# A change to a kernel

A Trainium2 kernel in Tile for eight cores. Each change is traced through the code before it is run; then its result is given, and at the end why.

## The inputs

From the reference program:

~~~python
D_MODEL = 2048
BATCH = 1
SEQ = 256
DEPTH = 1
N_HEADS = 16
HEAD_DIM = 128
D_LIN = N_HEADS * HEAD_DIM
CONV_QKV = 4
CHUNK = 64
POOL_WINDOWS = (2, 4, 8, 16)
N_POOL_GROUPS = len(POOL_WINDOWS)
D_POOL = D_MODEL
POOL_GROUP_DIM = D_POOL // N_POOL_GROUPS
D_FF = 5632
CONV_FFN = 3
EPS = 1e-6
D_IN_PROJ = 4 * D_LIN + 2 * N_HEADS + D_POOL + 2 * D_MODEL
kernel_name = "hybrid_gdn_pool_convglu_trunk"
_drawn_inputs = setup_float32
def setup_float32(seed: int = 0) -> dict:
    key = jax.random.key(0)
    ks = jax.random.split(key, 20)
    f32 = jnp.float32
    def nrm(k, shape, scale):
        return jax.random.normal(k, shape, f32) * scale
    def gain(k, shape):
        return 1.0 + 0.02 * jax.random.normal(k, shape, f32)
    x = jax.random.normal(ks[0], (BATCH, SEQ, D_MODEL), f32)
    a_init = jax.random.uniform(ks[4], (DEPTH, N_HEADS), f32, 1.0, 16.0)
    dt = jnp.exp(jax.random.uniform(ks[5], (DEPTH, N_HEADS), f32, np.log(1e-3), np.log(1e-1)))
    dt_bias = dt + jnp.log(-jnp.expm1(-dt))
    return {
        "x": x,
        "norm_mix_w": gain(ks[1], (DEPTH, D_MODEL)),
        "w_in": nrm(ks[2], (DEPTH, D_MODEL, D_IN_PROJ), D_MODEL ** -0.5),
        "conv_qkv_w": nrm(ks[3], (DEPTH, CONV_QKV, 3 * D_LIN), CONV_QKV ** -0.5),
        "a_log": jnp.log(a_init),
        "dt_bias": dt_bias,
        "gdn_norm_w": gain(ks[6], (DEPTH, HEAD_DIM)),
        "pool_w": nrm(ks[7], (DEPTH, N_POOL_GROUPS, POOL_GROUP_DIM, POOL_GROUP_DIM), POOL_GROUP_DIM ** -0.5),
        "pool_scale": gain(ks[8], (DEPTH, D_POOL)),
        "w_out": nrm(ks[9], (DEPTH, D_MODEL, D_MODEL), D_MODEL ** -0.5),
        "norm_ffn_w": gain(ks[10], (DEPTH, D_MODEL)),
        "w_up": nrm(ks[11], (DEPTH, D_MODEL, 2 * D_FF), D_MODEL ** -0.5),
        "conv_ffn_w": nrm(ks[12], (DEPTH, CONV_FFN, D_FF), CONV_FFN ** -0.5),
        "conv_ffn_b": nrm(ks[13], (DEPTH, D_FF), 0.02),
        "w_down": nrm(ks[14], (DEPTH, D_FF, D_MODEL), D_FF ** -0.5),
        "norm_final_w": gain(ks[15], (D_MODEL,)),
    }
def setup_float32(seed=0):
    import zlib
    import numpy as np
    out = dict(_drawn_inputs(seed))
    spreads = {}
    factors = {'norm_mix_w': 3.73,
     'gdn_norm_w': 26.761,
     'pool_scale': 22.147,
     'norm_ffn_w': 15.191,
     'conv_ffn_b': 21.378,
     'norm_final_w': 7.545}
    for name, (base, spread) in spreads.items():
        noise = np.random.default_rng([zlib.crc32(name.encode()), seed]).standard_normal(out[name].shape)
        drawn = base * np.exp(spread * noise) if base else spread * noise
        out[name] = __import__('jax').numpy.asarray(drawn.astype(out[name].dtype))
    for name, factor in factors.items():
        out[name] = (out[name] * factor).astype(out[name].dtype)
    return out
def setup_inputs():
    return {k: jnp.asarray(v).astype(jnp.bfloat16) for k, v in setup_float32(0).items()}
~~~

## The kernel

This version passes the check below. Parts that the changes do not touch are left out, as marked.

~~~python
import numpy as np
import ml_dtypes
import concourse.bass as bass
from concourse import mybir
AL = mybir.AluOpType
AF = mybir.ActivationFunctionType
BF = mybir.dt.bfloat16
F32 = mybir.dt.float32
I32 = mybir.dt.int32
EPS = 1e-6
G8 = [list(range(8))]
AX8 = ("core_a", "core_b", "hbm")
NL = (1, 2, 4, 8, 16, 32, 64)
def input_shard_spec():
    return {
        "a_log": (None, AX8),
        "dt_bias": (None, AX8),
        "pool_w": (None, ("core_a", "core_b"), None, "hbm"),
        "pool_scale": (None, AX8),
        "w_out": (None, None, AX8),
        "norm_ffn_w": (None, AX8),
        "conv_ffn_w": (None, None, AX8),
# ... lines 23 to 29 left out
    def negmask(s):
        bi, bj = i[:, None] // s, i[None, :] // s
        return -((bi % 2 == 1) & (bj == bi - 1)).astype(np.float32)
# ... lines 33 to 48 left out
def kernel(tc, ins, outs):
    nc = tc.nc
    V, S, P, T, SY = nc.vector, nc.scalar, nc.gpsimd, nc.tensor, nc.sync
    id_np, cb_np, pm_np = _tables()
    id_d = nc.inline_tensor(id_np, "idtab")
    cb_d = nc.inline_tensor(cb_np, "cbtab")
    pm_d = nc.inline_tensor(pm_np, "pmtab")
    x = ins["x"][0]
    w_in = ins["w_in"][0]
    w_up = ins["w_up"][0]
    with (
        tc.sbuf_pool(name="wt", bufs=1) as wp,
        tc.sbuf_pool(name="sb", bufs=1) as sb,
        tc.psum_pool(name="ps", bufs=1) as pp,
    ):
        def pj(shape, dt=F32, name="pj"):
            return pp.tile(shape, dt, name=name, tag="pj", bufs=3)
        def ch(shape, dt=F32, name="ch"):
            return pp.tile(shape, dt, name=name, tag="ch", bufs=3)
        def gd(shape, dt=F32, name="gd"):
            return pp.tile(shape, dt, name=name, tag="gd", bufs=2)
        xt = [sb.tile([128, 2048], BF, name=f"xt{b}", tag="b4", bufs=7) for b in range(2)]
        idt = sb.tile([128, 384], BF, name="idt")
        ident, triu, ones = idt[:, 0:128], idt[:, 128:256], idt[:, 256:384]
        triuE = idt[:, 128:384]
        nwr = sb.tile([16, 128], BF, name="nwr")
        rows = sb.tile([5, 128], BF, name="rows")
        adt = sb.tile([128, 4], BF, name="adt")
        cwr = sb.tile([4, 3, 256], BF, name="cwr", tag="rw")
        SY.dma_start(out=idt[:], in_=id_d[:, :])
        S.dma_start(out=nwr[:], in_=ins["norm_mix_w"][0].rearrange("(k p) -> k p", p=128))
        for b in range(2):
            for hh, q in ((0, SY), (1, S)):
                q.dma_start(out=xt[b][:, hh * 1024:(hh + 1) * 1024], in_=x[b * 128:(b + 1) * 128, hh * 1024:(hh + 1) * 1024])
        S.preload_act_table_set("natural_log_exp_and_others")
        zt = sb.tile([128, 128], BF, name="zt")
        V.memset(zt[:], 0.0)
        warm = pp.tile([128, 128], F32, name="warm", tag="gd", bufs=2)
        for i in range(32):
            T.matmul(warm[:], lhsT=zt[:], rhs=zt[:], start=True, stop=True)
        pid = SY.partition_id()
        pid_p = P.partition_id()
        def arena(name, n, tag):
            return wp.tile([128, n], BF, name=name, tag=tag)
        def view(t, off, c, k=16):
            return t[:, off:off + k * c].rearrange("p (k c) -> p k c", c=c)
        arA = arena("arA", 12288, "A")
        arB = arena("arB", 4096, "B")
        arC = arena("arC", 16384, "C")
        arG = arena("arG", 12288, "G")
        arE = arena("arE", 8192, "E")
        arK = arena("arK", 3976, "K")
        nmt = arK[:, 3080:3976].rearrange("p (l c) -> p l c", l=7)
        WINDOW = 4
        flight = []
        def bulk(out, in_):
            d = SY.dma_start(out=out, in_=in_)
            if len(flight) >= WINDOW:
                tc.add_manual_dep(d.ins, flight[-WINDOW].ins.name, mybir.DependencyInfo(mybir.DependencyClass.Sync, mybir.DependencyReason.DATA), reason="window")
            flight.append(d)
        def wload(t, src, off, width, pieces, dma=None):
            n = 16 // pieces
            for i in range(pieces):
                (dma or SY.dma_start)(
                    out=t[:, i * n:(i + 1) * n, 0:width],
                    in_=src[i * n * 128:(i + 1) * n * 128, off].rearrange("(k p) c -> p k c", p=128),
                )
        def wseg(t, slot, off, pieces=4):
            v = view(t, slot * 4096, 256)
            wload(v, w_in, bass.ds(off, 256), 256, pieces)
            return v
        cb = arK[:, 512:640]
        SY.dma_start(out=cb, in_=cb_d[:, :])
        wk = wseg(arA, 0, pid * 256 + 2048)
        SY.dma_start(out=cwr[:], in_=ins["conv_qkv_w"][0].rearrange("t (s r) -> t s r", s=3)[:, :, bass.ds(pid * 256, 256)])
        wba = view(arK, 0, 32)
        SY.dma_start(out=wba, in_=w_in[:, 8192:8224].rearrange("(k p) c -> p k c", p=128))
        SY.dma_start(out=adt[:, 0:2], in_=ins["a_log"][0:1, :].to_broadcast([128, 2]))
        SY.dma_start(out=adt[:, 2:4], in_=ins["dt_bias"][0:1, :].to_broadcast([128, 2]))
        wpp = wseg(arA, 1, pid * 256 + 8224)
        pmt = arK[:, 640:1026]
        SY.dma_start(out=pmt, in_=pm_d[bass.ds(pid, 1), :, :].rearrange("o p c -> (o p) c"))
        wq = wseg(arA, 2, pid * 256)
        wv = wseg(arB, 0, pid * 256 + 4096)
        SY.dma_start(out=rows[0:2, :], in_=ins["norm_ffn_w"][0].rearrange("(k p) -> k p", p=128))
        SY.dma_start(out=rows[2:4, :], in_=ins["pool_scale"][0].rearrange("(k p) -> k p", p=128))
        SY.dma_start(out=rows[4:5, :], in_=ins["gdn_norm_w"][:, :])
        plw = view(arK, 1544, 256, 4)
        SY.dma_start(out=plw, in_=ins["pool_w"][0, 0].rearrange("(k p) c -> p k c", p=128))
        wz = wseg(arC, 0, pid * 256 + 6144)
        wga = wseg(arC, 1, pid * 256 + 10272)
        wgb = wseg(arC, 2, pid * 256 + 12320)
        xo = view(arK, 2568, 256, 2)
        fwr = sb.tile([4, 704], BF, name="fwr", tag="rw")
        SY.dma_start(out=fwr[0:3, :], in_=ins["conv_ffn_w"][0])
        SY.dma_start(out=fwr[3:4, :], in_=ins["conv_ffn_b"][:, :])
        fnw = sb.tile([128, 256], BF, name="fnw")
        SY.dma_start(out=fnw[:], in_=ins["norm_final_w"][:].rearrange("(o f) -> o f", o=1).to_broadcast([128, 256]))
        wo = view(arC, 12288, 256)
        wload(wo, ins["w_out"][0], slice(0, 256), 256, 4)
        wg = view(arG, 0, 768)
        wload(wg, w_up, bass.ds(pid * 704, 704), 704, 16, dma=bulk)
        late = {}
        def load_up():
            t = arena("aru", 12288, "A")
            late["u"] = view(t, 0, 704)
            wload(late["u"], w_up, bass.ds(pid * 704 + 5632, 704), 704, 16, dma=bulk)
        def load_down():
# ... lines 157 to 160 left out
            P.tensor_copy(out=late["d"][0][0:1, 0:5:4, 0:1], in_=xall[0][0:1, 0:2, 0:1])
            wd = ins["w_down"][0]
            for i in range(6):
                d = late["d"][i]
                if i < 5:
                    for h in range(2):
                        bulk(d[:, h * 4:h * 4 + 4], wd.rearrange("(r q) c -> q r c", q=704)[i * 128:(i + 1) * 128, h * 4:h * 4 + 4])
                else:
                    for h in range(2):
                        bulk(d[h * 64:(h + 1) * 64], wd.rearrange("(j h q) c -> h q j c", h=2, q=704)[h, 640:704])
        lev = cb[:, 0:128]
        mhalf = sb.tile([128, 1], F32, name="mhalf")
        V.memset(mhalf[:], -0.5)
        onef = sb.tile([8, 1], F32, name="onef")
        V.memset(onef[:], 1.0)
        onec = sb.tile([128, 1], BF, name="onec")
        V.memset(onec[:], 1.0)
        raw = sb.tile([128, 3, 2, 259], BF, name="raw")
        V.memset(raw[:, :, :, 0:3], 0.0)
        gp = sb.tile([128, 6, 258], BF, name="gp")
        V.memset(gp[:, :, 0:2], 0.0)
        def rsqrt(src, n, name):
            a = sb.tile([128, n], I32, name=f"ri_{name}")
            y = sb.tile([128, n], F32, name=f"ry_{name}")
            xh = sb.tile([128, n], F32, name=f"rx_{name}")
            t = sb.tile([128, n], F32, name=f"rt_{name}")
            V.tensor_scalar(out=a[:], in0=src.bitcast(I32), scalar1=1, scalar2=None, op0=AL.logical_shift_right)
            V.tensor_scalar(out=y[:].bitcast(I32), in0=a[:], scalar1=-1, scalar2=0x5F3759DF, op0=AL.mult, op1=AL.add)
            V.tensor_scalar(out=xh[:], in0=src, scalar1=-0.5, scalar2=None, op0=AL.mult)
            for i in range(3):
                V.tensor_tensor(out=t[:], in0=y[:], in1=y[:], op=AL.mult)
                V.tensor_tensor(out=t[:], in0=t[:], in1=xh[:], op=AL.mult)
                V.scalar_tensor_tensor(out=y[:], in0=t[:], scalar=1.5, in1=y[:], op0=AL.add, op1=AL.mult)
            return y
        def rpow(src, n, name):
            y = sb.tile([128, n], F32, name=f"rp_{name}")
            P.tensor_tensor(out=y[:], in0=src, in1=mhalf[:].to_broadcast([128, n]), op=AL.pow)
            return y
        def hilo(src, n, name):
            hl = sb.tile([128, 2, n], BF, name=f"hl_{name}")
            V.tensor_copy(out=hl[:, 0], in_=src)
            V.tensor_tensor(out=hl[:, 1], in0=src, in1=hl[:, 0], op=AL.subtract)
            return hl
        pv = gd([128, 16], BF, name="pv")
        T.transpose(out=pv[:], in_=nwr[:, :], identity=ident[0:16, 0:16])
        nw = sb.tile([128, 16], F32, name="nw")
        V.tensor_copy(out=nw[:], in_=pv[:])
        hT = sb.tile([128, 16, 256], BF, name="hT")
        ss0 = sb.tile([128, 3], F32, name="ss0")
        jx = sb.tile([128, 2048], BF, name="jx", tag="b4", bufs=7)
        ms = sb.tile([128, 2], F32, name="ms0")
        with tc.manual_schedule(engines={mybir.EngineType.Activation, mybir.EngineType.DVE}):
            pid_v = V.partition_id()
            for b in range(2):
                if b == 0:
                    S.activation(out=jx[:], in_=xt[b][:], func=AF.Square, accum_out=ss0[:, b:b + 1])
                bs = slice(b * 128, (b + 1) * 128)
                for g in range(2):
                    pt = (ch if b == 1 and g == 1 else pj)([128, 8, 128], BF, name="pt")
                    for k in range(8):
                        T.transpose(out=pt[:, k, :], in_=xt[b][:, (g * 8 + k) * 128:(g * 8 + k + 1) * 128], identity=ident)
                    if b == 0 or g == 0:
                        V.tensor_tensor(out=hT[:, g * 8:g * 8 + 8, bs], in0=pt[:], in1=nw[:, g * 8:g * 8 + 8].unsqueeze(2).to_broadcast([128, 8, 128]), op=AL.mult)
                    else:
                        for k in range(8):
                            S.activation(out=hT[:, 8 + k, bs], in_=pt[:, k, :], func=AF.Copy, scale=nw[:, 8 + k:9 + k])
            S.activation(out=jx[:, 0:1024], in_=xt[1][:, 0:1024], func=AF.Square, accum_out=ss0[:, 1:2])
            V.tensor_tensor_reduce(out=jx[:, 1024:2048], in0=xt[1][:, 1024:2048], in1=xt[1][:, 1024:2048], scale=1.0, scalar=0.0, op0=AL.mult, op1=AL.add, accum_out=ss0[:, 2:3])
            V.tensor_tensor(out=ss0[:, 1:2], in0=ss0[:, 1:2], in1=ss0[:, 2:3], op=AL.add)
            V.tensor_scalar(out=ms[:], in0=ss0[:, 0:2], scalar1=1.0 / 2048, scalar2=EPS, op0=AL.mult, op1=AL.add)
            for b in range(2):
                V.tensor_copy(out=xo[:, b, :], in_=xt[b][:, bass.ds(pid_v * 256, 256)])
# ... lines 233 to 236 left out
        cwv = sb.tile([128, 24], BF, name="cwv")
        V.tensor_copy(out=cwv[:], in_=pc[:])
        dg = arE[:, 0:3072].rearrange("p (a b) -> p a b", b=128)
        def build_dg(s):
            P.tensor_tensor(
                out=dg[:, s * 8:(s + 1) * 8, :],
                in0=ident.unsqueeze(1).to_broadcast([128, 8, 128]),
                in1=cwv[:, s * 8:(s + 1) * 8].unsqueeze(2).to_broadcast([128, 8, 128]),
                op=AL.mult,
            )
        yqk = arE[:, 3072:4096].rearrange("p (s h t) -> p s h t", s=2, h=2)
        sq = sb.tile([128, 2, 2, 256], BF, name="sq", tag="c2", bufs=2)
        sse = sb.tile([128, 2, 2, 2], F32, name="sse")
        LT = sb.tile([128, 2, 384], BF, name="LT")
        PT = sb.tile([128, 2, 384], BF, name="PT")
        U, X = [None, None], [None, None]
        epsq = sb.tile([128, 2, 2], F32, name="epsq")
        yb = sb.tile([128, 2, 256], BF, name="yb", tag="u1")
        hold = {}
        po = [None, None]
        with tc.manual_schedule(engines={mybir.EngineType.Pool}):
            wsel = sb.tile([128, 16, 4], BF, name="wsel")
            for k in range(2):
                P.tensor_copy(out=wsel[:, :, 2 * k:2 * k + 2], in_=wba[:, :, bass.ds(pid_p * 2 + 16 * k, 2)])
            rstd = rpow(ms[:], 2, "x")
            build_dg(1)
            build_dg(0)
            build_dg(2)
        rhl = hilo(rstd[:], 2, "x")
        rB = sb.tile([128, 256], F32, name="rB")
        rB2 = rB[:].unsqueeze(1).to_broadcast([128, 2, 256])
        def half_mm(wt, b, ps, o):
            for kt in range(16):
                T.matmul(ps[:, o, :], lhsT=wt[:, kt, o * 128:(o + 1) * 128], rhs=hT[:, kt, b * 128:(b + 1) * 128], start=kt == 0, stop=kt == 15)
        def half_post(ps, b, name):
            sc = sb.tile([128, 2, 128], BF, name=f"sc_{name}", tag="sc", bufs=2)
            V.tensor_tensor(out=sc[:], in0=ps[:], in1=rB[:, b * 128:(b + 1) * 128].unsqueeze(1).to_broadcast([128, 2, 128]), op=AL.mult)
            th = sb.tile([128, 2, 128], BF, name=f"th_{name}", tag="tg", bufs=2)
            S.activation(out=th[:], in_=sc[:], func=AF.Tanh, scale=0.5)
            return sc, th
        def gate(wt, b, name, between=None):
            ps = pj([128, 2, 128], name=name)
            half_mm(wt, b, ps, 0)
            if between is not None:
                between()
            half_mm(wt, b, ps, 1)
            return half_post(ps, b, name)
        def gate_z(b, between=None):
            return z_gate(*gate(wz, b, "pz", between))
        def z_post(ps, b):
            return z_gate(*half_post(ps, b, "pz"))
        def z_gate(sc, th):
            zz = sb.tile([128, 2, 128], BF, name="zz", bufs=1)
            V.scalar_tensor_tensor(out=zz[:], in0=th[:], scalar=1.0, in1=sc[:], op0=AL.add, op1=AL.mult)
            return zz
        def gate_a(b, zz, between=None):
            sc, th = gate(wga, b, "pga", between)
            g0 = sb.tile([128, 2, 128], BF, name="g0", bufs=1)
            V.scalar_tensor_tensor(out=g0[:], in0=th[:], scalar=1.0, in1=zz[:], op0=AL.add, op1=AL.mult)
            g1 = sb.tile([128, 2, 128], BF, name=f"g1{b}")
            V.tensor_scalar(out=g1[:], in0=g0[:], scalar1=gw[:], scalar2=None, op0=AL.mult)
            return g1
        def gate_b(b):
            sc, th = gate(wgb, b, "pgb")
            ybg = sb.tile([128, 2, 128], BF, name=f"ybg{b}")
            V.scalar_tensor_tensor(out=ybg[:], in0=th[:], scalar=1.0, in1=yb[:, :, b * 128:(b + 1) * 128], op0=AL.add, op1=AL.mult)
            return ybg
        mixT, xall, rstB, resid, r8 = ([None] * 2 for _ in range(5))
        def onorm(b):
            sso = sb.tile([128, 2], F32, name=f"sso{b}")
            junk = sb.tile([128, 128], BF, name="junk", bufs=2)
            for h in range(2):
                S.activation(out=junk[:], in_=po[b][:, h, :], func=AF.Square, accum_out=sso[:, h:h + 1])
            fo = sb.tile([128, 2], F32, name=f"fo{b}")
            V.scalar_tensor_tensor(out=fo[:], in0=sso[:], scalar=1.0 / 128, in1=epsq[:, b, :], op0=AL.mult, op1=AL.add)
            fr = rpow(fo[:], 2, f"o{b}")
            on = sb.tile([128, 2, 128], BF, name="on", bufs=1)
            for h in range(2):
                S.activation(out=on[:, h, :], in_=po[b][:, h, :], func=AF.Copy, scale=fr[:, h:h + 1])
            return on
        def mix(b, on, g1, ybg):
            pt = gd([128, 2, 128], BF, name="pto")
            for h in range(2):
                T.transpose(out=pt[:, h, :], in_=on[:, h, :], identity=ident)
            m0 = sb.tile([128, 2, 128], BF, name="m0", bufs=1)
            V.tensor_tensor(out=m0[:], in0=pt[:], in1=g1[:], op=AL.mult)
            mx = sb.tile([128, 256], BF, name=f"mx{b}")
            V.tensor_tensor(out=mx[:].rearrange("p (h t) -> p h t", h=2), in0=m0[:], in1=ybg[:], op=AL.add)
            return mx
        def conv_post(s, h, pcv):
            th = sb.tile([128, 256], F32, name="th", tag="f2", bufs=2)
            S.activation(out=th[:], in_=pcv[h][:], func=AF.Tanh, scale=0.5)
            V.scalar_tensor_tensor(out=yqk[:, s, h, :], in0=th[:], scalar=1.0, in1=pcv[h][:], op0=AL.add, op1=AL.mult)
            S.activation(out=sq[:, s, h, :], in_=yqk[:, s, h, :], func=AF.Square)
        def conv_mm(s, h, j, pcv):
            T.matmul(pcv[h][:], lhsT=dg[:, (s * 2 + h) * 4 + j, :], rhs=raw[:, s, h, j:j + 256], start=j == 0, stop=j == 3)
        def norms(s):
            pss = gd([128, 2, 2], name="pss")
            for b in range(2):
                for h in range(2):
                    T.matmul(pss[:, b, h:h + 1], lhsT=sq[:, s, h, b * 128:(b + 1) * 128], rhs=onec[:], start=True, stop=True)
            V.tensor_scalar(out=sse[:, s], in0=pss[:], scalar1=4 * EPS, scalar2=None, op0=AL.add)
        def gram_mm(s, h, pool=gd):
            pg = pool([128, 384], name="pg")
            T.matmul(pg[:, 0:256], lhsT=yqk[:, 1, h, 0:128], rhs=yqk[:, s, h, :], start=True, stop=True)
            T.matmul(pg[:, 256:384], lhsT=yqk[:, 1, h, 128:256], rhs=yqk[:, s, h, 128:256], start=True, stop=True)
            return pg
        def gram_post(h, pg, dst, cj, DT):
            V.scalar_tensor_tensor(out=dst[:, h, 0:256], in0=pg[:, 0:256], scalar=cj[:, 0, h:h + 1], in1=DT[:, h, 0:256], op0=AL.mult, op1=AL.mult)
            return V.scalar_tensor_tensor(out=dst[:, h, 256:384], in0=pg[:, 256:384], scalar=cj[:, 1, h:h + 1], in1=DT[:, h, 256:384], op0=AL.mult, op1=AL.mult)
        def stream():
            ps = pj([128, 2, 256], name="pu")
# ... lines 349 to 352 left out
            u = sb.tile([128, 2, 256], BF, name="u", tag="u1")
            for b in range(2):
                S.activation(out=u[:, b, :], in_=ps[:, b, :], func=AF.Copy, scale=rstd[:, b:b + 1])
            def proj(ps, wt, o):
                for kt in range(16):
                    T.matmul(ps[:, o, :], lhsT=wt[:, kt, o * 128:(o + 1) * 128], rhs=hT[:, kt, :], start=kt == 0, stop=kt == 15)
                    yield
            pq = pj([128, 2, 256], name="pp0")
            yield from proj(pq, wq, 0)
            pld = sb.tile([128, 512], BF, name="pld")
# ... lines 363 to 369 left out
            pall = [sb.tile([128, 8, 256], BF, name=f"pall{m}", tag="b4", bufs=7) for m in range(2)]
# ... lines 371 to 396 left out
            for b in range(2):
                sl = PT[:, :, 256 * b:256 * b + 128]
                P.affine_select(out=sl, in_=sl, pattern=[[0, 2], [1, 128]], compare_op=AL.is_ge, fill=0.0, base=0, channel_multiplier=-1)
            pz = pj([128, 2, 128], name="pz")
            half_mm(wz, 0, pz, 0)
# ... lines 402 to 410 left out
            th = sb.tile([128, 2, 256], F32, name="th", tag="f2", bufs=2)
            S.activation(out=th[:], in_=pcv[:], func=AF.Tanh, scale=0.5)
            yv = sb.tile([128, 2, 256], BF, name="yv")
# ... lines 414 to 419 left out
            psel = sb.tile([128, 2, 2, 256], BF, name="psel", tag="c2", bufs=2)
# ... lines 421 to 428 left out
        st_ = stream()
        def fill(n):
            for _ in range(n):
                if next(st_, 0) == 0:
                    break
        with tc.manual_schedule(engines={mybir.EngineType.PE}):
            ps = [[(pj if b == 0 else ch)([128, 128], name=f"pp1{o}{b}") for b in range(2)] for o in range(2)]
            def k_mm(g, b):
                for kt in range(g * 8, g * 8 + 8):
                    for o in range(2):
                        T.matmul(ps[o][b][:], lhsT=wk[:, kt, o * 128:(o + 1) * 128], rhs=hT[:, kt, b * 128:(b + 1) * 128], start=kt == 0, stop=kt == 15)
# ... lines 440 to 456 left out
            ba = sb.tile([128, 2, 4], F32, name="ba")
            V.tensor_tensor(out=ba[:], in0=pba[:], in1=rstd[:].unsqueeze(2).to_broadcast([128, 2, 4]), op=AL.mult)
            adf = sb.tile([128, 4], F32, name="adf")
            V.tensor_copy(out=adf[:], in_=adt[:])
            nea = sb.tile([128, 2], F32, name="nea")
            S.activation(out=nea[:], in_=adf[:, 0:2], func=AF.Exp)
            xa = sb.tile([128, 2, 2], F32, name="xa")
            V.tensor_tensor(out=xa[:], in0=ba[:, :, 2:4], in1=adf[:, 2:4].unsqueeze(1).to_broadcast([128, 2, 2]), op=AL.add)
            nab = sb.tile([128, 2, 2], F32, name="nab")
            V.scalar_tensor_tensor(out=nab[:], in0=xa[:], scalar=-1.0, in1=xa[:], op0=AL.mult, op1=AL.min)
            ex = sb.tile([128, 2, 2], F32, name="ex")
            S.activation(out=ex[:], in_=nab[:], func=AF.Exp)
            ln = sb.tile([128, 2, 2], F32, name="ln")
            S.activation(out=ln[:], in_=ex[:], func=AF.Ln, bias=1.0)
            sp = sb.tile([128, 2, 2], F32, name="sp")
            V.scalar_tensor_tensor(out=sp[:], in0=xa[:], scalar=0.0, in1=ln[:], op0=AL.max, op1=AL.add)
            gg = sb.tile([128, 2, 2], F32, name="gg")
            V.scalar_tensor_tensor(out=gg[:], in0=sp[:], scalar=-1.0, in1=nea[:].unsqueeze(1).to_broadcast([128, 2, 2]), op0=AL.mult, op1=AL.mult)
            tb0 = sb.tile([128, 2, 2], F32, name="tb0")
            tbi = sb.tile([128, 2, 2], F32, name="tbi")
            V.scalar_tensor_tensor(out=tbi[:], in0=ln[:], scalar=0.0, in1=ba[:, :, 0:2], op0=AL.mult, op1=AL.add)
            S.activation(out=tb0[:], in_=tbi[:], func=AF.Tanh, scale=0.5)
            beta = sb.tile([128, 2, 2], F32, name="beta")
            V.tensor_scalar(out=beta[:], in0=tb0[:], scalar1=0.5, scalar2=0.5, op0=AL.mult, op1=AL.add)
            ghl = hilo(gg[:].rearrange("p b h -> p (b h)"), 4, "g")
            fill(9)
            pcv = [ch([128, 256], name=f"pcv{h}") for h in range(2)]
            for h in range(2):
# ... lines 485 to 495 left out
                for i in range(2):
                    T.matmul(pgg[:, h, :], lhsT=ghl[:, i, h:h + 1].to_broadcast([128, 128]), rhs=triuE, start=i == 0, stop=False)
                    T.matmul(pgg[:, h, 128:256], lhsT=ghl[:, i, 2 + h:3 + h].to_broadcast([128, 128]), rhs=triu, start=False, stop=i == 1)
            gcol = sb.tile([128, 2, 2], F32, name="gcol")
            V.tensor_copy(out=gcol[:], in_=pgc[:])
            DT = sb.tile([128, 2, 384], BF, name="DT")
            for h in range(2):
                E = sb.tile([128, 384], F32, name="E", tag="f2", bufs=2)
                if h == 0:
                    V.tensor_scalar(out=E[:, 0:256], in0=pgg[:, h, :], scalar1=gcol[:, 0, h:h + 1], scalar2=0.0, op0=AL.subtract, op1=AL.min)
                    V.tensor_scalar(out=E[:, 256:384], in0=pgg[:, h, 128:256], scalar1=gcol[:, 1, h:h + 1], scalar2=0.0, op0=AL.subtract, op1=AL.min)
                else:
                    S.activation(out=E[:, 0:256], in_=pgg[:, h, :], func=AF.Relu, scale=-1.0, bias=gcol[:, 0, h:h + 1])
                    S.activation(out=E[:, 256:384], in_=pgg[:, h, 128:256], func=AF.Relu, scale=-1.0, bias=gcol[:, 1, h:h + 1])
                S.activation(out=DT[:, h, :], in_=E[:], func=AF.Exp, scale=1.0 if h == 0 else -1.0)
            hold["DT"] = DT
            pgs = [gram_mm(1, 0), gram_mm(1, 1, ch)]
            fill(9)
            norms(1)
            cc_ = sb.tile([128, 2, 2], F32, name="cc_")
            V.reciprocal(out=cc_[:], in_=sse[:, 1])
            cj = sb.tile([128, 2, 2], F32, name="cj")
            V.tensor_tensor(out=cj[:], in0=cc_[:], in1=beta[:], op=AL.mult)
            hold["cj"] = cj
            for li in range(7):
                V.tensor_scalar(out=nmt[:, li, :], in0=lev, scalar1=float(li), scalar2=-1.0, op0=AL.is_equal, op1=AL.mult)
            for h in range(2):
                lt_last = gram_post(h, pgs[h], LT, cj, DT)
            diag = LT[:].rearrange("p h (b t) -> p h b t", t=128)[:, :, 0:3:2, :]
            LS = []
            for li in range(7):
                t = arE[:, 4096 + 512 * li:4608 + 512 * li].rearrange("p (h b t) -> p h b t", h=2, b=2)
                (V if li < 3 else P).tensor_tensor(out=t, in0=diag, in1=nmt[:, li, :].unsqueeze(1).unsqueeze(1).to_broadcast([128, 2, 2, 128]), op=AL.mult)
                LS.append(t)
            rsk = rpow(sse[:, 1].rearrange("p b h -> p (b h)"), 4, "k")
            rtk = sb.tile([128, 4], F32, name="rtk")
            mk = sb.tile([128, 1], F32, name="mk")
            with tc.issue_after(lt_last.ins):
                V.tensor_copy(out=mk[:], in_=pmt[:, 384:385])
                V.tensor_tensor(out=rtk[:], in0=rsk[:], in1=sse[:, 1].rearrange("p b h -> p (b h)"), op=AL.mult)
            fill(14)
            pls = []
            for b in range(2):
                pl = ch([128, 2, 128], BF, name="pl")
                for h in range(2):
                    T.transpose(out=pl[:, h, :], in_=LS[0][:, h, b, :], identity=ident)
                pls.append(pl)
            for b in range(2):
                XU = sb.tile([128, 2, 2, 128], BF, name=f"XU{b}", bufs=2)
                V.tensor_tensor(out=XU[:, 0], in0=pls[b][:], in1=ident.unsqueeze(1).to_broadcast([128, 2, 128]), op=AL.add)
                V.tensor_tensor(out=XU[:, 1], in0=LS[0][:, :, b, :], in1=ident.unsqueeze(1).to_broadcast([128, 2, 128]), op=AL.add)
                X[b], U[b] = XU[:, 0], XU[:, 1]
            fill(5)
            for li in range(1, 7):
                last = li == 6
                W = []
                for b in range(2):
                    p1 = ch([128, 2, 128], name="p1")
                    for h in range(2):
                        T.matmul(p1[:, h, :], lhsT=LS[li][:, h, b, :], rhs=X[b][:, h, :], start=True, stop=True)
                    w = sb.tile([128, 2, 128], BF, name=f"W{b}", bufs=2)
                    V.tensor_tensor(out=w[:], in0=p1[:], in1=ident.unsqueeze(1).to_broadcast([128, 2, 128]), op=AL.add)
                    W.append(w)
                fill(4)
                for b in range(2):
                    XU = sb.tile([128, 2, 2, 128], BF, name=f"XU{b}", bufs=2)
                    if not last:
                        px = ch([128, 2, 128], name="p2x")
                        for h in range(2):
# ... lines 565 to 569 left out
                    if b == 0:
                        V.tensor_copy(out=XU[:, 1], in_=pu[:])
                    else:
                        S.copy(out=XU[:, 1], in_=pu[:])
                    X[b], U[b] = XU[:, 0], XU[:, 1]
                fill(3)
            fill(1000)
            vh = sb.tile([128, 2, 2, 128], BF, name="vh")
            for b in range(2):
# ... lines 579 to 582 left out
            vec = sb.tile([128, 5], F32, name="vec")
            V.tensor_copy(out=vec[:], in_=pv2[:, 0:5])
            hps = sb.tile([128, 2], F32, name="hps")
            V.tensor_scalar(out=hps[:], in0=vec[:, 2:4], scalar1=0.5, scalar2=None, op0=AL.mult)
            gw = sb.tile([128, 1], F32, name="gw")
            V.tensor_scalar(out=gw[:], in0=vec[:, 4:5], scalar1=0.25, scalar2=None, op0=AL.mult)
            pf = gd([128, 6, 4], BF, name="pf")
            for i in range(6):
                m = 128 if i < 5 else 64
                T.transpose(out=pf[0:m, i, :], in_=fwr[:, i * 128:i * 128 + m], identity=ident[0:4, 0:4])
            fv = sb.tile([128, 6, 4], F32, name="fv")
# ... lines 594 to 601 left out
            w1 = sb.tile([128, 2, 128], BF, name="w1")
            S.copy(out=w1[:], in_=pw[:])
            def first_po():
                po[0] = gd([128, 2, 128], name="po0")
                for h in range(2):
                    T.matmul(po[0][:, h, :], lhsT=PT[:, h, 0:128], rhs=w1[:, h, :], start=True, stop=True)
# ... lines 608 to 610 left out
            mx = mix(0, on, g1, ybg)
        def allgather(dst, src):
            with tc.collective(replica_groups=G8, shared_outs=[dst[:]], sems=1) as cc:
                (rv,) = cc.sems
                inc = cc.remote_dma_broadcast_einops(dst[:], src[:], remote_sem=rv, repeat="R p f -> S p R f")
                cc.wait_inc(rv, inc, acquire=[dst[:]])
        def arena4(name):
            return sb.tile([128, 8, 256], BF, name=name, tag="b4", bufs=7)
# ... lines 619 to 621 left out
        def wout(b):
            x1w[b] = sb.tile([128, 256], BF, name=f"x1w{b}")
            sqx[b] = sb.tile([128, 2, 128], BF, name="sqx", bufs=1)
            x1T[b] = sb.tile([128, 2, 128], BF, name="x1T", bufs=1)
            for o in range(2):
                ps = (pj, ch)[o]([128, 128], name=f"pwo{o}")
                T.matmul(ps[:], lhsT=xo[:, b, o * 128:(o + 1) * 128], rhs=ident, start=True, stop=False)
                for kt in range(16):
                    T.matmul(ps[:], lhsT=wo[:, kt, o * 128:(o + 1) * 128], rhs=mixT[b][:, kt // 2, (kt % 2) * 128:(kt % 2) * 128 + 128], start=False, stop=kt == 15)
                V.tensor_scalar(out=x1w[b][:, o * 128:(o + 1) * 128], in0=ps[:], scalar1=vec[:, o:o + 1], scalar2=None, op0=AL.mult)
                S.activation(out=sqx[b][:, o, :], in_=ps[:], func=AF.Square)
                V.tensor_copy(out=x1T[b][:, o, :], in_=ps[:])
        def wout_rows(b):
            pr = gd([1, 128], name="prr")
            for o in range(2):
                T.matmul(pr[:], lhsT=onec[:], rhs=sqx[b][:, o, :], start=o == 0, stop=o == 1)
            rr[b] = sb.tile([1, 128], F32, name=f"rr{b}")
            V.tensor_copy(out=rr[b][:], in_=pr[:])
        def wout_resid(b):
            pt = gd([128, 256], BF, name="ptx")
            for o in range(2):
                T.transpose(out=pt[:, o * 128:(o + 1) * 128], in_=x1T[b][:, o, :], identity=ident)
            x1k[b] = sb.tile([128, 256], BF, name=f"x1k{b}")
            S.copy(out=x1k[b][:], in_=pt[:])
        class Coll:
            def __init__(self, dsts):
                self.cm = tc.collective(replica_groups=G8, shared_outs=[d[:] for d in dsts], sems=len(dsts))
                self.cc = self.cm.__enter__()
                self.idx = {id(d): n for n, d in enumerate(dsts)}
                self.inc = {}
            def send(self, dst, src, pat="R p f -> S p R f"):
                n = self.idx[id(dst)]
                self.inc[n] = self.cc.remote_dma_broadcast_einops(dst[:], src, remote_sem=self.cc.sems[n], repeat=pat)
            def wait(self, dst):
                n = self.idx[id(dst)]
                self.cc.wait_inc(self.cc.sems[n], self.inc[n], acquire=[dst[:]])
            def close(self):
                self.cm.__exit__(None, None, None)
        def rms_col(b):
            pq = gd([128, 1], name="pq")
            T.matmul(pq[:], lhsT=r8[b][:], rhs=onef[:], start=True, stop=True)
            ms = sb.tile([128, 1], F32, name=f"msf{b}")
            V.tensor_scalar(out=ms[:], in0=pq[:], scalar1=1.0 / 2048, scalar2=EPS, op0=AL.mult, op1=AL.add)
            rs[b] = rpow(ms[:], 1, f"f{b}")
            return ms
        def rms_split(b, ms):
            irs = sb.tile([128, 1], F32, name=f"irs{b}")
            V.tensor_tensor(out=irs[:], in0=ms[:], in1=rs[b][:], op=AL.mult)
            return hilo(rs[b][:], 1, f"f{b}"), irs
        def rms_bcast(b, rhl):
            pB = gd([128, 128], name="pB")
            for i in range(2):
                T.matmul(pB[:], lhsT=rhl[:, i, :].to_broadcast([128, 128]), rhs=ident, start=i == 0, stop=i == 1)
            rstB[b] = sb.tile([128, 128], F32, name=f"rstB{b}")
            V.tensor_copy(out=rstB[b][:], in_=pB[:])
        act = [[None] * 3 for _ in range(2)]
        def act_alloc(b):
            act[b] = [sb.tile([128, 2, 128], BF, name=f"act{b}{k}", tag=f"ac{k}", bufs=1) for k in range(3)]
        ag = [[None] * 3 for _ in range(2)]
        def up_mm(b, pg, w, i):
            for kt in range(16):
                T.matmul(pg[:], lhsT=w[:, kt, i * 128:i * 128 + 128], rhs=xall[b][:, kt // 2, (kt % 2) * 128:(kt % 2) * 128 + 128], start=kt == 0, stop=kt == 15)
        def ffn_tile(b, i, mid=None):
            pg = pj([128, 128], name="pgt")
            up_mm(b, pg, wg, i)
            if mid is not None:
                mid()
            if i == 5:
                return pg, pg
            pu = ch([128, 128], name="put")
            up_mm(b, pu, late["u"], i)
            return pg, pu
        SLOT = {0: (0, 0), 5: (0, 1), 1: (1, 0), 2: (1, 1), 3: (2, 0), 4: (2, 1)}
        def gate_post(b, i, pq, fill=None):
            pg, pu = pq
            m = 128 if i < 5 else 64
            V.tensor_tensor(out=gp[0:m, i, 2 + b * 128:130 + b * 128], in0=pg[0:m, :], in1=rstB[b][0:m, :], op=AL.mult)
            t1 = sb.tile([128, 128], F32, name="t1", tag="tt", bufs=4)
            if fill is not None:
                fill()
            V.tensor_scalar(out=t1[0:m, :], in0=gp[0:m, i, b * 128:b * 128 + 128], scalar1=fv[0:m, i, 0:1], scalar2=fv[0:m, i, 3:4], op0=AL.mult, op1=AL.add)
            t2 = sb.tile([128, 128], F32, name="t2", tag="tt", bufs=4)
            V.scalar_tensor_tensor(out=t2[0:m, :], in0=gp[0:m, i, b * 128 + 1:b * 128 + 129], scalar=fv[0:m, i, 1:2], in1=t1[0:m, :], op0=AL.mult, op1=AL.add)
            t3 = sb.tile([128, 128], F32, name="t3", tag="tt", bufs=4)
            V.scalar_tensor_tensor(out=t3[0:m, :], in0=gp[0:m, i, b * 128 + 2:b * 128 + 130], scalar=fv[0:m, i, 2:3], in1=t2[0:m, :], op0=AL.mult, op1=AL.add)
            ge = sb.tile([128, 128], F32, name="ge", bufs=3)
            if i < 5:
                S.activation(out=ge[:], in_=t3[:], func=AF.Gelu)
            else:
                S.activation(out=ge[64:128, :], in_=t3[0:64, :], func=AF.Gelu)
            return b, i, pu, ge
        def up_post(q):
            b, i, pu, ge = q
            k, hf = SLOT[i]
            if i < 5:
                V.tensor_tensor(out=act[b][k][:, hf, :], in0=pu[:], in1=ge[:], op=AL.mult)
            else:
                tl = sb.tile([128, 128], BF, name="tl", bufs=1)
                V.tensor_tensor(out=tl[64:128, :], in0=pu[64:128, :], in1=ge[64:128, :], op=AL.mult)
                S.activation(out=act[b][k][0:64, hf, :], in_=tl[64:128, :], func=AF.Copy, scale=mk[0:64, :])
                V.tensor_scalar(out=act[b][k][64:128, hf, :], in0=tl[64:128, :], scalar1=mk[64:128, :], scalar2=None, op0=AL.mult)
        def last_tiles(b, mid=None):
            pa, pb = [pj([128, 128], name="pgt") for _ in range(2)]
            ua, ub = [ch([128, 128], name="put") for _ in range(2)]
            up_mm(b, pa, wg, 3)
            up_mm(b, pb, wg, 4)
            if mid is not None:
                mid()
            up_mm(b, ua, late["u"], 3)
            up_mm(b, ub, late["u"], 4)
            return (pa, ua), (pb, ub)
        def act_src(b, k):
            return act[b][k].rearrange("p j t -> p (j t)")
        def x1_scaled(b, irs):
            xs = sb.tile([128, 2, 256], BF, name=f"xs{b}", tag="xs", bufs=1)
            V.tensor_scalar(out=xs[:, 0], in0=x1k[b][:], scalar1=irs[:], scalar2=None, op0=AL.mult)
            V.scalar_tensor_tensor(out=xs[:, 1], in0=x1k[b][:], scalar=irs[:], in1=xs[:, 0], op0=AL.mult, op1=AL.subtract)
            return xs
        def down(b, xs, ts):
            pd = [ch([128, 128], name="pd"), pj([128, 128], name="pd")]
            def mm(n, lhsT, rhs, start=False, stop=False):
                T.matmul(pd[n][:], lhsT=lhsT, rhs=rhs[:, n * 128:(n + 1) * 128], start=start, stop=stop)
            def tile_mm(n, i):
                k, hf = SLOT[i]
                for r in range(8):
                    mm(n, ag[b][k][:, r, hf * 128:hf * 128 + 128], late["d"][i][:, r, :], stop=i == 4 and r == 7)
            for n in range(2):
                for i in range(2):
                    mm(n, ident, xs[:, i, :], start=i == 0)
                tile_mm(n, 0)
                for j in range(4):
                    mm(n, ts[:, j, :], late["d"][5][:, j, :])
            for n in range(2):
                tile_mm(n, 1)
                tile_mm(n, 2)
            for n in range(2):
                tile_mm(n, 3)
                tile_mm(n, 4)
            return pd
        def tail_sum(b):
            ts = sb.tile([128, 4, 128], BF, name="ts", bufs=1)
            tv = ag[b][0].rearrange("p (j h) t -> p j h t", h=2)
            V.tensor_tensor(out=ts[:], in0=tv[:, :, 0, 128:256], in1=tv[:, :, 1, 128:256], op=AL.add)
            return ts
        ssf, x2, ga, s8 = ([None] * 2 for _ in range(4))
        def square(b, pd, n):
            if n == 0:
                ssf[b] = sb.tile([128, 2], F32, name=f"ssf{b}")
                x2[b] = [sb.tile([128, 128], BF, name=f"x2{b}{m}") for m in range(2)]
            jk = sb.tile([128, 128], BF, name="jk", bufs=2)
            S.activation(out=jk[:], in_=pd[n][:], func=AF.Square, scale=rs[b][:], accum_out=ssf[b][:, n:n + 1])
            V.scalar_tensor_tensor(out=x2[b][n][:], in0=pd[n][:], scalar=rs[b][:], in1=fnw[:, n * 128:(n + 1) * 128], op0=AL.mult, op1=AL.mult)
        def gath_alloc(b):
            gt = arena4(f"gath{b}")
            gt = gt[:].rearrange("p r c -> p (r c)")
            ga[b] = [gt[:, n * 1024:(n + 1) * 1024].rearrange("p (r c) -> p r c", c=128) for n in range(2)]
            s8[b] = sb.tile([128, 8, 2], F32, name=f"s8{b}")
        def final_rms(b):
            sm = sb.tile([128, 1], F32, name=f"sm{b}")
            V.reduce_sum(out=sm[:], in_=s8[b][:].rearrange("p r n -> p (r n)"), axis=mybir.AxisListType.X)
            ms = sb.tile([128, 1], F32, name=f"msz{b}")
            V.tensor_scalar(out=ms[:], in0=sm[:], scalar1=1.0 / 2048, scalar2=EPS, op0=AL.mult, op1=AL.add)
            return rpow(ms[:], 1, f"z{b}")
        def store(b, rz, on_act):
            of = arena4(f"of{b}")
            for h in range(2):
                for n in range(2):
                    dst, src = of[:, h * 4:h * 4 + 4, n * 128:(n + 1) * 128], ga[b][n][:, h * 4:h * 4 + 4, :]
                    if on_act and h == 1:
                        S.activation(out=dst, in_=src, func=AF.Copy, scale=rz[:])
                    else:
                        V.tensor_scalar(out=dst, in0=src, scalar1=rz[:], scalar2=None, op0=AL.mult)
            ov = outs[0][0, b * 128:(b + 1) * 128, :]
            SY.dma_start(out=ov[:, 0:1024], in_=of[:, 0:4].rearrange("p r c -> p (r c)"))
            (S if on_act else SY).dma_start(out=ov[:, 1024:2048], in_=of[:, 4:8].rearrange("p r c -> p (r c)"))
        with tc.manual_schedule(engines={mybir.EngineType.PE, mybir.EngineType.Pool, mybir.EngineType.DVE}):
            pr = ch([128, 2, 128], name="pr")
            for h in range(2):
                T.matmul(pr[:, h, :], lhsT=LT[:, h, 128:256], rhs=w1[:, h, :], start=True, stop=True)
            r2 = sb.tile([128, 2, 128], BF, name="r2")
            V.tensor_tensor(out=r2[:], in0=vh[:, 1], in1=pr[:], op=AL.subtract)
            w2 = sb.tile([128, 2, 128], BF, name="w2")
            def second_w():
                pw2 = ch([128, 2, 128], name="pw2")
                for h in range(2):
                    T.matmul(pw2[:, h, :], lhsT=U[1][:, h, :], rhs=r2[:, h, :], start=True, stop=True)
                S.copy(out=w2[:], in_=pw2[:])
            zz = gate_z(1, second_w)
            po[1] = gd([128, 2, 128], name="po1")
            for h in range(2):
                T.matmul(po[1][:, h, :], lhsT=PT[:, h, 128:256], rhs=w1[:, h, :], start=True, stop=False)
                T.matmul(po[1][:, h, :], lhsT=PT[:, h, 256:384], rhs=w2[:, h, :], start=False, stop=True)
            on1 = onorm(1)
            xall[0] = arena4("xall0")
            r8[0] = sb.tile([8, 128], F32, name="r80")
            mixT[1] = arena4("mixT1")
            ca = Coll([xall[0], r8[0], mixT[1]])
            def first_out():
                wout(0)
                ca.send(xall[0], x1w[0][:])
# ... lines 822 to 825 left out
            ybg = gate_b(1)
            ca.wait(xall[0])
            load_down()
            ca.wait(r8[0])
            act_alloc(0)
            st = {}
            def mid_a0():
                st["mx"] = mix(1, on1, g1, ybg)
                ca.send(mixT[1], st["mx"][:])
                st["ms"] = rms_col(0)
                V.tensor_copy(out=wg[:, :, 704:768], in_=late["u"][:, :, 640:704])
            pg0 = ffn_tile(0, 0, mid_a0)
            pg5 = ffn_tile(0, 5)
            rhl, irs0 = rms_split(0, st["ms"])
            rms_bcast(0, rhl)
            q0 = gate_post(0, 0, pg0)
            ca.wait(mixT[1])
            ca.close()
            pg1 = ffn_tile(0, 1)
            q5 = gate_post(0, 5, pg5, lambda: up_post(q0))
            for k in range(3):
                ag[0][k] = arena4(f"ag0{k}")
                if k == 0:
                    xall[1] = arena4("xall1")
            r8[1] = sb.tile([8, 128], F32, name="r81")
            cb_ = Coll([ag[0][0], xall[1], r8[1], ag[0][1], ag[0][2]])
            q1 = gate_post(0, 1, pg1, lambda: up_post(q5))
            cb_.send(ag[0][0], act_src(0, 0))
            up_post(q1)
            wout(1)
            cb_.send(xall[1], x1w[1][:])
            pg2 = ffn_tile(0, 2)
            q2 = gate_post(0, 2, pg2)
            xs0 = x1_scaled(0, irs0)
            st = {}
            def mid_a3():
                wout_rows(1)
                cb_.send(r8[1], rr[1][:], "R p f -> S (R p) f")
                wout_resid(1)
            pg3, pg4 = last_tiles(0, mid_a3)
            q3 = gate_post(0, 3, pg3, lambda: up_post(q2))
            cb_.wait(ag[0][0])
            cb_.send(ag[0][1], act_src(0, 1))
            ts0 = tail_sum(0)
            q4 = gate_post(0, 4, pg4)
            up_post(q3)
            up_post(q4)
            cb_.send(ag[0][2], act_src(0, 2))
            cb_.wait(xall[1])
            cb_.wait(r8[1])
            ms1 = rms_col(1)
            cb_.wait(ag[0][1])
            cb_.wait(ag[0][2])
            cb_.close()
            pd = down(0, xs0, ts0)
            rhl, irs1 = rms_split(1, ms1)
            xs1 = x1_scaled(1, irs1)
            rms_bcast(1, rhl)
            act_alloc(1)
            for n in range(2):
                square(0, pd, n)
            gath_alloc(0)
            for k in range(3):
                ag[1][k] = arena4(f"ag1{k}")
            cd = Coll([s8[0], ga[0][0], ga[0][1], ag[1][0], ag[1][1], ag[1][2]])
            cd.send(s8[0], ssf[0][:])
            cd.send(ga[0][0], x2[0][0][:])
            cd.send(ga[0][1], x2[0][1][:])
            pg0 = ffn_tile(1, 0)
            q0 = gate_post(1, 0, pg0)
            cd.wait(s8[0])
            cd.wait(ga[0][0])
            cd.wait(ga[0][1])
            pg5 = ffn_tile(1, 5)
            q5 = gate_post(1, 5, pg5, lambda: up_post(q0))
            rz = final_rms(0)
            pg1 = ffn_tile(1, 1)
            q1 = gate_post(1, 1, pg1, lambda: up_post(q5))
            cd.send(ag[1][0], act_src(1, 0))
            store(0, rz, False)
            pg2 = ffn_tile(1, 2)
            q2 = gate_post(1, 2, pg2, lambda: up_post(q1))
            pg3, pg4 = last_tiles(1)
            cd.wait(ag[1][0])
            ts1 = tail_sum(1)
            q3 = gate_post(1, 3, pg3, lambda: up_post(q2))
            cd.send(ag[1][1], act_src(1, 1))
            q4 = gate_post(1, 4, pg4)
            up_post(q3)
            up_post(q4)
            cd.send(ag[1][2], act_src(1, 2))
            cd.wait(ag[1][1])
            cd.wait(ag[1][2])
            cd.close()
            pd = down(1, xs1, ts1)
            gath_alloc(1)
            ce = Coll([s8[1], ga[1][0], ga[1][1]])
            square(1, pd, 0)
            ce.send(ga[1][0], x2[1][0][:])
            square(1, pd, 1)
            ce.send(s8[1], ssf[1][:])
            ce.send(ga[1][1], x2[1][1][:])
            ce.wait(s8[1])
            rz = final_rms(1)
            ce.wait(ga[1][0])
            ce.wait(ga[1][1])
            ce.close()
            store(1, rz, True)
~~~

## The check

Each version is built for the chip and then run in the instruction-level simulator with its race detector on. The run must end, and the outputs must be finite and agree with the reference within bounds. A version can fail by a data race, a semaphore race, a deadlock, NaN or inf, wrong values, a read of memory that it has not written, or a refusal by the build. The simulator fills memory that was never written with NaN and refuses most reads of bytes that still belong to an earlier tile. Tile gives a tile its slot at its first write; tiles of one tag take their slots in the order in which the code first writes them, while other ready work may be reordered; a deadlock over slots is found when the kernel is built.

## Change 1, to the kernel above

~~~diff
--- before.py
+++ after.py
@@ -75,11 +75,12 @@
         rows = sb.tile([5, 128], BF, name="rows")
         adt = sb.tile([128, 4], BF, name="adt")
         cwr = sb.tile([4, 3, 256], BF, name="cwr", tag="rw")
-        SY.dma_start(out=idt[:], in_=id_d[:, :])
-        S.dma_start(out=nwr[:], in_=ins["norm_mix_w"][0].rearrange("(k p) -> k p", p=128))
         for b in range(2):
             for hh, q in ((0, SY), (1, S)):
                 q.dma_start(out=xt[b][:, hh * 1024:(hh + 1) * 1024], in_=x[b * 128:(b + 1) * 128, hh * 1024:(hh + 1) * 1024])
+            if b == 0:
+                SY.dma_start(out=idt[:], in_=id_d[:, :])
+                S.dma_start(out=nwr[:], in_=ins["norm_mix_w"][0].rearrange("(k p) -> k p", p=128))
         S.preload_act_table_set("natural_log_exp_and_others")
         zt = sb.tile([128, 128], BF, name="zt")
         V.memset(zt[:], 0.0)
@@ -204,13 +205,13 @@
         pv = gd([128, 16], BF, name="pv")
         T.transpose(out=pv[:], in_=nwr[:, :], identity=ident[0:16, 0:16])
         nw = sb.tile([128, 16], F32, name="nw")
-        V.tensor_copy(out=nw[:], in_=pv[:])
         hT = sb.tile([128, 16, 256], BF, name="hT")
         ss0 = sb.tile([128, 3], F32, name="ss0")
         jx = sb.tile([128, 2048], BF, name="jx", tag="b4", bufs=7)
         ms = sb.tile([128, 2], F32, name="ms0")
         with tc.manual_schedule(engines={mybir.EngineType.Activation, mybir.EngineType.DVE}):
             pid_v = V.partition_id()
+            V.tensor_copy(out=nw[:], in_=pv[:])
             for b in range(2):
                 if b == 0:
                     S.activation(out=jx[:], in_=xt[b][:], func=AF.Square, accum_out=ss0[:, b:b + 1])
@@ -510,7 +511,7 @@
                 S.activation(out=DT[:, h, :], in_=E[:], func=AF.Exp, scale=1.0 if h == 0 else -1.0)
             hold["DT"] = DT
             pgs = [gram_mm(1, 0), gram_mm(1, 1, ch)]
-            fill(9)
+            fill(13)
             norms(1)
             cc_ = sb.tile([128, 2, 2], F32, name="cc_")
             V.reciprocal(out=cc_[:], in_=sse[:, 1])
@@ -533,7 +534,7 @@
             with tc.issue_after(lt_last.ins):
                 V.tensor_copy(out=mk[:], in_=pmt[:, 384:385])
                 V.tensor_tensor(out=rtk[:], in0=rsk[:], in1=sse[:, 1].rearrange("p b h -> p (b h)"), op=AL.mult)
-            fill(14)
+            fill(17)
             pls = []
             for b in range(2):
                 pl = ch([128, 2, 128], BF, name="pl")
@@ -737,7 +738,7 @@
             V.tensor_scalar(out=xs[:, 0], in0=x1k[b][:], scalar1=irs[:], scalar2=None, op0=AL.mult)
             V.scalar_tensor_tensor(out=xs[:, 1], in0=x1k[b][:], scalar=irs[:], in1=xs[:, 0], op0=AL.mult, op1=AL.subtract)
             return xs
-        def down(b, xs, ts):
+        def down(b, xs, ts, mid=None):
             pd = [ch([128, 128], name="pd"), pj([128, 128], name="pd")]
             def mm(n, lhsT, rhs, start=False, stop=False):
                 T.matmul(pd[n][:], lhsT=lhsT, rhs=rhs[:, n * 128:(n + 1) * 128], start=start, stop=stop)
@@ -751,6 +752,8 @@
                 tile_mm(n, 0)
                 for j in range(4):
                     mm(n, ts[:, j, :], late["d"][5][:, j, :])
+            if mid is not None:
+                mid()
             for n in range(2):
                 tile_mm(n, 1)
                 tile_mm(n, 2)
@@ -784,16 +787,15 @@
             return rpow(ms[:], 1, f"z{b}")
         def store(b, rz, on_act):
             of = arena4(f"of{b}")
-            for h in range(2):
+            ov = outs[0][0, b * 128:(b + 1) * 128, :]
+            for lo, hi, q in ((0, 2, SY), (2, 5, SY), (5, 8, S)):
                 for n in range(2):
-                    dst, src = of[:, h * 4:h * 4 + 4, n * 128:(n + 1) * 128], ga[b][n][:, h * 4:h * 4 + 4, :]
-                    if on_act and h == 1:
+                    dst, src = of[:, lo:hi, n * 128:(n + 1) * 128], ga[b][n][:, lo:hi, :]
+                    if on_act and q is S:
                         S.activation(out=dst, in_=src, func=AF.Copy, scale=rz[:])
                     else:
                         V.tensor_scalar(out=dst, in0=src, scalar1=rz[:], scalar2=None, op0=AL.mult)
-            ov = outs[0][0, b * 128:(b + 1) * 128, :]
-            SY.dma_start(out=ov[:, 0:1024], in_=of[:, 0:4].rearrange("p r c -> p (r c)"))
-            (S if on_act else SY).dma_start(out=ov[:, 1024:2048], in_=of[:, 4:8].rearrange("p r c -> p (r c)"))
+                (q if on_act else SY).dma_start(out=ov[:, lo * 256:hi * 256], in_=of[:, lo:hi].rearrange("p r c -> p (r c)"))
         with tc.manual_schedule(engines={mybir.EngineType.PE, mybir.EngineType.Pool, mybir.EngineType.DVE}):
             pr = ch([128, 2, 128], name="pr")
             for h in range(2):
@@ -873,11 +875,13 @@
             cb_.send(ag[0][2], act_src(0, 2))
             cb_.wait(xall[1])
             cb_.wait(r8[1])
-            ms1 = rms_col(1)
             cb_.wait(ag[0][1])
-            cb_.wait(ag[0][2])
+            def mid_down():
+                st["ms"] = rms_col(1)
+                cb_.wait(ag[0][2])
+            pd = down(0, xs0, ts0, mid_down)
             cb_.close()
-            pd = down(0, xs0, ts0)
+            ms1 = st["ms"]
             rhl, irs1 = rms_split(1, ms1)
             xs1 = x1_scaled(1, irs1)
             rms_bcast(1, rhl)
~~~

### Trace

1. The diff, hunk by hunk.
 - Preamble: the `idt` and `nwr` loads move behind the two halves of `xt[0]`.
 - `V.tensor_copy(out=nw[:], in_=pv[:])` moves inside the Activation/DVE `manual_schedule`; it touches a `gd` bank and `nw`.
 - `fill(9)` becomes `fill(13)` and `fill(14)` becomes `fill(17)`. This moves PE work of `stream` relative to the main chain (tags `pj`, `ch`, `gd`).
 - `down` gains a `mid` callback between tile 0 plus tail and tiles 1 and 2.
 - `store` is cut in three ranges of r, (0,2), (2,5), (5,8), with one DMA each.
 - `rms_col(1)` and `cb_.wait(ag[0][2])` move into `mid_down`; `cb_.close()` moves behind `down(0)`.

2. Preamble. Can anything read `idt` or `nwr` before the moved loads? The first traced readers are `T.transpose(out=pv[:], in_=nwr[:, :], identity=ident[0:16, 0:16])` and the `pt` transposes, both far below the loads. The `b == 0` branch runs once, so each tile still gets one load. `idt` and `nwr` have tags of their own. In `b4` the first writes remain `xt0`, `xt1`, `jx`. The loads run on the same two queues, and the readers depend on the data rather than on queue position. Nothing is lost but some time.

3. `nw`. The DVE list in the block is now `partition_id`, the copy of `pv`, the multiply into `hT` for b=0 g=0, and so on. Does the fixed order close a cycle? The copy needs `pv`, which needs PE, `nwr` and `idt`; none of these needs a DVE instruction of the block. In `gd` (2 slots), `warm` is written first and `pv` second. The first reader, `in1=nw[:, g * 8:g * 8 + 8]`, comes after the copy on DVE. The ACT readers `scale=nw[:, 8 + k:9 + k]` come at b=1, g=1. So the writer precedes every reader in the trace, and no engine waits on itself.

4. Fill counts. Cumulative yields were 9, 18, 32, 37; they are now 9, 22, 39, 44. Could the generator reach a name or a `hold` entry before it is set? `hold["DT"]` is set before `fill(13)`, `hold["cj"]` after it at 22 yields, and `rtk` and `mk` before `fill(17)`.
 Grams of q need both halves of the `wq` projection. `proj` yields 16 times for each `o`, so 32 yields pass in the q projection alone, on top of whatever the four left-out lines for `pu` yield. At 22 yields no q gram can have been reached. At 39 yields `cj` and `DT` already exist.

5. PSUM slots under the fill shift. PE is manual in that block; could PE stop at a slot whose release needs later PE work? Take the stretch at 39 yields. The generator holds at most an unfinished `pj` tile in the printed projections: `pu`, then `pq`. `pj` has 3 slots, and the four k tiles took two of them, long since read by the conv path.
 The main chain after `fill(17)` uses `ch`: two `pl`, then `p1` and `p2x`. Each is read by DVE, or `p2x` by ACT, without needing further PE work, so its slot frees by itself. Even if the generator held one `ch` tile open, the two remaining slots would turn over.
 Parts of `stream` are left out, so its exact tags there cannot be followed; the printed lines show no slot cycle.

6. SBUF tags under the shift. `f2` (2 slots) gets `E` for h=0 and h=1 before `fill(13)`; their reader `S.activation(out=DT[:, h, :], in_=E[:]` needs only earlier data. A later `th` of the stream follows them in code order both before and after the change. `u` and `yb` share `u1`, but the first write of `u` comes earlier in `stream` than any use of `yb` by `gate_b`. `LS` starts at column 4096 of `arE`, past `dg` (0 to 3072) and `yqk` (3072 to 4096), so the earlier q work overlaps no bytes with it.

7. `down(0, xs0, ts0, mid_down)`. Which data do the matmuls before `mid` need? `ident` with `xs`, `tile_mm(n, 0)` with `SLOT[0] = (0, 0)`, hence `ag[0][0]`, then `ts`. `cb_.wait(ag[0][0])` came before `tail_sum(0)`.
 After `mid`, tiles 1 and 2 have k = 1, thus `ag[0][1]`, whose wait stands just before `mid_down`. Tiles 3 and 4 have k = 2, thus `ag[0][2]`, whose wait is inside `mid` and traced before them. Every gather buffer is acquired before its first reader.

8. Does the inserted matmul disturb the two open groups? `pd[0]` is a `ch` bank and `pd[1]` a `pj` bank, while `rms_col` writes `pq = gd([128, 1], name="pq")`. The three tags take 3+3+2 = 8 banks, one tile each. The Trainium skill's PSUM page states that a first matmul clears written bits over its own 2 KiB bank and the quadrants it writes. `start=True` on `pq` therefore cannot clear bits of `pd`. Within each `pd[n]` there is one `start` (i == 0) and one `stop`, at i == 4 and r == 7, still last.

9. Can `gd` block PE there? The tiles before `pq` are `prr` and `ptx` of `mid_a3`. Their readers, `V.tensor_copy(out=rr[b][:]` and `S.copy(out=x1k[b][:]`, stand earlier. The matmul reads `r8[1]`, acquired by `cb_.wait(r8[1])` before `down`. Then DVE makes `ms` and Pool runs `rpow`; neither needs a later PE instruction.

10. Order against other cores. On Pool, `rpow` now comes after the wait on `ag[0][1]` and before the wait on `ag[0][2]`. What fills those semaphores are the sends `cb_.send(ag[0][1], ...)` and `cb_.send(ag[0][2], ...)`, which every core traces before `down`. No core's send depends on another core's `mid_down`. `cb_.close()` comes after all five waits and before `cd = Coll(...)`. Reading gathered buffers before close already has printed form in `tail_sum(0)`; those readers have their own acquire, so they do not rest on the close.

11. Names. `st` was reassigned to `{}` before `mid_a3`; `irs0` had already taken the old `st["ms"]`. `mid_down` sets `st["ms"]` during `down`, and `ms1 = st["ms"]` comes after. `rs[1]` is set by the same `rms_col`, ahead of `rms_split(1, ms1)`. `xs` has one slot: `xs1` is first written after the matmuls that read `xs0`. `down(1, xs1, ts1)` leaves `mid` at None.

12. `store`. Columns: `lo * 256:hi * 256` gives 0:512, 512:1280, 1280:2048, which together make 2048. Source rows lo:hi of `ga[b][n]` go to columns n*128 of `of`; r*256 + n*128 is the same mapping as before. Both n halves are written before the DMA of that range.
 With `on_act` False all DMAs go on SY and all scaling on DVE. With True, the third range is scaled on ACT and sent from S, with the dependency on `of[:, 5:8]` tracked. ACT takes a per-partition scale `rz`. All in SBUF, bf16 to bf16, so operands are legal.

13. Weighing. No fault was found. The riskiest new access is the read of `ag[0][2]` by tiles 3 and 4; `cb_.wait(ag[0][2])` in `mid_down` closes it, called ahead of both loops. The remaining doubt lies in the left-out lines of `stream` under the new fill counts. The forecast is that the version passes.

Verdict before the run: it passes the check (chance of passing: 86 in 100).

### Result

The version passed the check.

## Why change 1 passed

A near version failed with a data race:

~~~text
concourse.bass_interp.WorkerRaceCondition: Worker process crashed during simulation: 1 (exit code 1), 2 (exit code 1), 3 (exit code 1), 4 (exit code 1), 5 (exit code 1), 6 (exit code 1), 7 (exit code 1), 8 (exit code 1)
Worker 1 raised bass_rust.RaceCondition: Multi-core race on ag02_1473: prior op issued by core 0, current op issued by core 0 (detected on core 0)
READ(ag02_1473) without proper synchronization with prior op WRITE(ag02_1473) that updates collective_1_88 to 18, but this READ only waited on collective_1_88 >= 16.
[cut]
~~~

From that version to this one:

~~~diff
--- before.py
+++ after.py
@@ -788,14 +788,13 @@
         def store(b, rz, on_act):
             of = arena4(f"of{b}")
-            for h in range(2):
+            ov = outs[0][0, b * 128:(b + 1) * 128, :]
+            for lo, hi, q in ((0, 2, SY), (2, 5, SY), (5, 8, S)):
                 for n in range(2):
-                    dst, src = of[:, h * 4:h * 4 + 4, n * 128:(n + 1) * 128], ga[b][n][:, h * 4:h * 4 + 4, :]
-                    if on_act and h == 1:
+                    dst, src = of[:, lo:hi, n * 128:(n + 1) * 128], ga[b][n][:, lo:hi, :]
+                    if on_act and q is S:
                         S.activation(out=dst, in_=src, func=AF.Copy, scale=rz[:])
                     else:
                         V.tensor_scalar(out=dst, in0=src, scalar1=rz[:], scalar2=None, op0=AL.mult)
-            ov = outs[0][0, b * 128:(b + 1) * 128, :]
-            SY.dma_start(out=ov[:, 0:1024], in_=of[:, 0:4].rearrange("p r c -> p (r c)"))
-            (S if on_act else SY).dma_start(out=ov[:, 1024:2048], in_=of[:, 4:8].rearrange("p r c -> p (r c)"))
+                (q if on_act else SY).dma_start(out=ov[:, lo * 256:hi * 256], in_=of[:, lo:hi].rearrange("p r c -> p (r c)"))
         with tc.manual_schedule(engines={mybir.EngineType.PE, mybir.EngineType.Pool, mybir.EngineType.DVE}):
             pr = ch([128, 2, 128], name="pr")
@@ -880,6 +879,6 @@
             def mid_down():
                 st["ms"] = rms_col(1)
+                cb_.wait(ag[0][2])
             pd = down(0, xs0, ts0, mid_down)
-            cb_.wait(ag[0][2])
             cb_.close()
             ms1 = st["ms"]
~~~

Tiles 3 and 4 have `SLOT` (2, 0) and (2, 1), so `tile_mm(n, 3)` and `tile_mm(n, 4)` read `ag[0][2]`, which the eight cores' pushes fill. The rule, from the tools' source: `wait_inc` by default runs nothing and holds no engine; this core's later accesses of the buffers in `acquire=` wait for the count. "Later" means later in the code, so the line must be traced before the matmuls.

Here `mid_down` calls `cb_.wait(ag[0][2])`, and `down` runs `mid()` after tile 0 and the tail, ahead of the loops over tiles 1 to 4. So each matmul on `ag[0][2]` carries the wait.

In the near version the same wait stood after `pd = down(0, xs0, ts0, mid_down)`: the matmuls had already been traced without it. The message reports this: a READ of `ag02_1473` that waited only on `collective_1_88 >= 16`, against a WRITE raising it to 18. It does not name the reading instruction; likely it is a matmul of tile 3 or 4. Likely the 16 was left by an earlier use of that semaphore, and 18 is the first push's 2 on top.

The first matmuls of `down` and `rms_col(1)` do not touch `ag[0][2]`, so they would be free of this wait even if it stood before `down`.

On a chip. No chip run of this version is shown, and a pass in the simulator leaves that open.

The trace in hindsight. Step 7 decided it: it paired `SLOT` k = 1 and k = 2 with the waits before and inside `mid_down`.

Step 10 is false in "On Pool, `rpow` now comes after the wait on `ag[0][1]`": that wait executes nothing on Pool and holds later accesses of `ag[0][1]`, which `rpow` is not. Its conclusion, that every core traces its sends before `down`, stands.

Step 4's "32 yields pass in the q projection alone" is a guess: only `proj(pq, wq, 0)`, 16 yields, is printed. Steps 5 and 6 also leaned on left-out lines of `stream`. The pass settles those doubts about 22, 39 and 44 yields for this build; it does not show where the generator stood.

To carry over. When a consumer of gathered data is split by a callback, check for each gathered buffer that its `wait_inc` with that buffer in `acquire=` is traced before the first access; a declaration after the readers orders nothing for them.
